# A change to a kernel

A Trainium2 kernel in raw Bass. Each change is traced through the code before it is run; then its result is given, and at the end why.

## The inputs

From the reference program:

~~~python
D_MODEL = 1024
BATCH = 1
SEQ = 1024
DEPTH = 1
ML_WIDTH = D_MODEL // 2
ML_HEADS = 4
ML_HEAD_DIM = ML_WIDTH // ML_HEADS
ML_CHUNK = 128
G_WIDTH = D_MODEL // 4
G_HEADS = 4
G_HEAD_DIM = G_WIDTH // G_HEADS
G_CHUNK = 128
C_WIDTH = D_MODEL // 4
C_GROUPS = 4
CONV_WIDTH = 31
MIX_WIDTH = ML_WIDTH + G_WIDTH + C_WIDTH
P_IN = 4 * ML_WIDTH + 2 * ML_HEADS + 2 * G_WIDTH + 2 * C_WIDTH
N_EXPERTS = 16
N_GROUPS = 4
EXPERTS_PER_GROUP = N_EXPERTS // N_GROUPS
TOP_K = 2
D_EXPERT = D_MODEL // 2
DEEPNORM_ALPHA = (2.0 * DEPTH) ** 0.25
DEEPNORM_BETA = (8.0 * DEPTH) ** -0.25
LN_EPS = 1e-5
kernel_name = "hybrid_mlstm_gmlp_conv_groupmoe_deepnorm"
~~~

The reference program's inputs, by name, type and shape:

~~~text
x: float32 [1, 1024, 1024]
w_in: float32 [1, 1024, 3080]
b_in: float32 [1, 3080]
mlstm_norm_w: float32 [1, 512]
gmlp_norm_w: float32 [1, 256]
gmlp_norm_b: float32 [1, 256]
gmlp_ws: float32 [1, 4, 128, 128]
gmlp_bs: float32 [1, 4, 128]
conv_w: float32 [1, 31, 256]
conv_b: float32 [1, 256]
conv_norm_w: float32 [1, 256]
conv_norm_b: float32 [1, 256]
w_out: float32 [1, 1024, 1024]
ln1_w: float32 [1, 1024]
ln1_b: float32 [1, 1024]
router_w: float32 [1024, 16]
router_b: float32 [16]
w_gate: float32 [1, 16, 1024, 512]
w_up: float32 [1, 16, 1024, 512]
w_down: float32 [1, 16, 512, 1024]
ln2_w: float32 [1, 1024]
ln2_b: float32 [1, 1024]
~~~

## The kernel

This version passes the check below. Parts that the changes do not touch are left out, as marked.

~~~python
from contextlib import ExitStack
import concourse.bass as bass
import numpy as np
from concourse import mybir
F32 = mybir.dt.float32
F32R = mybir.dt.float32r
I32 = mybir.dt.int32
BF16 = mybir.dt.bfloat16
ALU = mybir.AluOpType
AF = mybir.ActivationFunctionType
AX = mybir.AxisListType
P = 128
# ... lines 13 to 15 left out
T = SEQ // P
# ... lines 17 to 23 left out
NE = 16
# ... lines 25 to 54 left out
def chunk_steps(eng, step, own=None):
# ... lines 56 to 80 left out
    def link(self, ins):
        self.eng.wait_ge(self.sem, self.done(ins))
# ... lines 83 to 87 left out
def hybrid_kernel(nc, x, w_in, b_in, mlstm_norm_w, gmlp_norm_w, gmlp_norm_b, gmlp_ws, gmlp_bs,
# ... lines 89 to 91 left out
    with ctx:
# ... lines 93 to 129 left out
        work = sb("work", [P, NF])
        used = {"a": 0, "b": 0, "c": 0, "d": 0}
        def at(phase, *shape):
            n = int(np.prod(shape))
            o = used[phase]
            used[phase] = o + n
            assert used[phase] <= NF, (phase, used[phase])
            v = work[:, o:o + n]
            if len(shape) == 2:
                v = v.rearrange("p (a b) -> p a b", a=shape[0])
            elif len(shape) == 3:
                v = v.rearrange("p (a b c) -> p a b c", a=shape[0], b=shape[1])
            return v
# ... lines 143 to 149 left out
            o = small_used[0]
            small_used[0] = o + n
            assert o + n <= SMALL, o + n
            v = small[:, o:o + n]
            if len(shape) == 2:
                v = v.rearrange("p (a b) -> p a b", a=shape[0])
            elif len(shape) == 3:
                v = v.rearrange("p (a b c) -> p a b c", a=shape[0], b=shape[1])
            return v
        NC_ = T * HEADS
        uS = sm(NC_)
        w4 = sm(4, NC_)
        logits = sm(T, NE)
        cols = sm(80)
        convw = cols[:, 0:2 * TAPS].rearrange("p (f j) -> p f j", f=2)
        convc = cols[:, 2 * TAPS:2 * TAPS + 6].rearrange("p (i f) -> p i f", i=3)
        bs_col = cols[:, 68:72]
        bq_fm = cols[:, 72:80]
        slot = sm(2, T)
        gatew = sm(2, T)
        st_a = sm(T, 6)
        mv_a = sm(T, 2)
        rs_a = sm(T)
        st_b = sm(HEADS, 6)
        mv_b = sm(HEADS, 2)
        rs_b = sm(HEADS)
        den = sm(HEADS)
        st_c = sm(2, 6)
        mv_c = sm(2)
        rs_c = sm(1)
        mv_f = sm(T, 2)
        rs_f = sm(T)
        shift_f = sm(T)
        rb = sm(NE)
        i_lo = sm(P)
        i_desc = sm(NE)
        i_thr = sm(T - 1)
        i_tok = sm(T)
        tok1 = sb("tile_tokens", [P, 1], I32)[:, :]
        parts = sb("slot_parts", [P, 2, 2, T], I32)
        sloti = sb("slot_index", [P, 2, T], I32)
        tok = sb("token_index", [P, 32], I32)
        ntiles = sb("extra_tiles", [1, 3], I32)
        place = sm(NE // 2)
        b_tm = at("a", 5, 512)
        mlw = at("a", MLW)
        gnw = at("a", 2, GW)
        wsT = at("a", HEADS, P)
        ev = at("a", 4, 512)
        ug = at("a", T, GW)
        gates = at("a", T, 2 * HEADS)
        wsl = ev[:, 2, :].rearrange("p (h n) -> p h n", h=HEADS)
        packed = ev[0:80, 3, 0:P]
        gt = at("a", 10, NC_)
        gT = at("a", 3, P)
        grow = at("a", 5, NC_)
        spare = arena[:, 4096:8192]
        halves = lambda v: v.rearrange("p (h n) -> p h n", h=HEADS)
        XRb = [XR, WR[:, 16384:16384 + 2 * KC * P].rearrange("p (h k n) -> p h k n", h=2, k=KC)]
        def halves(v):
            return v.rearrange("p (h n) -> p h n", h=HEADS)
        kT = at("b", HEADS, P)
        vw = at("b", HEADS, DH + 1)
        num = at("b", HEADS, DH + 1)
        hb0 = at("b", GW)
        nmask = at("b", P)
        used["b"] = 4 * 512
        og0 = at("b", HEADS, DH)
        ha = at("b", HEADS, DH)
        C = at("b", HEADS, DH + 1)
        rw = at("b", KC, NE)
        used["b"] = 5 * 512 + MLW + 2 * GW + HEADS * P
        ln1 = at("b", 2, D)
        kin = [at("b", HEADS, DH), halves(spare[:, 0:MLW])]
        qin = [at("b", HEADS, P), halves(spare[:, MLW:2 * MLW])]
        nm = [at("b", HEADS, P), halves(spare[:, 2 * MLW:3 * MLW])]
        vau = [at("b", HEADS, DH + 1), halves(spare[:, 2304:2304 + HEADS * (DH + 1)])]
        og = [og0, halves(spare[:, 3 * MLW:4 * MLW])]
        hbin = [hb0, spare[:, 4 * MLW:4 * MLW + GW]]
        xin = [rows[:, 0], rows[:, 3]]
# ... lines 230 to 235 stand in the diff
        disp = whole[:, 2 * T * (P + 64):2 * T * (P + 64) + T * NE].rearrange("p (t e) -> p t e", t=T)
        ones_bf = whole[:, 2 * T * (P + 64) + T * NE:2 * T * (P + 64) + T * NE + P]
        stri = whole[:, 2 * T * (P + 64) + T * NE + P:2 * T * (P + 64) + T * NE + 2 * P]
# ... lines 239 to 245 stand in the diff
        hot_tile = at("c", 2 * T, 32)
        tok_sum = at("c", 64)
        packing = at("c", 2, NE // 2)[0:1]
        packed_sum = at("c", 2)[0:1]
        sil = at("d", DE)
        hid = at("d", DE)
        xe = at("d", D)
        ys = at("d", D)
        ln2 = at("d", 2, D)
        last_rows = at("d", D)
        psum = ctx.enter_context(nc.psum_tensor("banks", [P, 8, 512], F32))
        def bank(i):
            return psum[:, i, :]
        def by_rows(v):
            return v.partition_broadcast(P)
        bias_loads = [(b_tm[:, i, 0:w], by_rows(b_in[0, c:c + w])) for i, (c, w) in
                       enumerate(((C_GATE, 2 * HEADS + GW), (C_GV, GW), (C_K, MLW), (C_V, MLW), (C_O, MLW)))]
        first_bias, small_loads = bias_loads[0], bias_loads[1:]
        small_loads += [(wsl, gmlp_ws[0].rearrange("h t s -> t h s")),
                        (mlw, by_rows(mlstm_norm_w[0])), (gnw[:, 0, :], by_rows(gmlp_norm_w[0])), (gnw[:, 1, :], by_rows(gmlp_norm_b[0])),
                        (packed[0:TAPS, :], conv_w[0, :, 0:P]), (packed[TAPS:2 * TAPS, :], conv_w[0, :, P:CW]),
                        (packed[68:72, :], gmlp_bs[0]),
                        (packed[72:76, :], b_in[0, C_Q:C_Q + MLW].rearrange("(f p) -> f p", p=P)),
                        (packed[76:80, :], b_in[0, C_CA:C_CA + 2 * CW].rearrange("(f p) -> f p", p=P)),
                        (rb, by_rows(router_b))]
        small_loads += [(packed[62 + 2 * i:64 + 2 * i, :], v[0].rearrange("(f p) -> f p", p=P)) for i, v in enumerate((conv_b, conv_norm_w, conv_norm_b))]
        SMALL_LOADS = len(small_loads)
        st_full = [sem(f"stage{i}_loaded") for i in range(UNITS)]
        small_in, bias_in = sem("small_loaded"), sem("first_bias_loaded")
        made = sem("constants_made")
        xt_ready, xt_hi, xt_lo = sem("x_transposed"), sem("x_hi"), sem("x_lo")
        w_hi, w_lo, w_free = sem("weights_hi"), sem("weights_lo"), sem("weights_used")
        proj_done, proj_read = sem("projected"), sem("projection_read")
        act_done = sem("projection_activated")
        og_ready = sem("output_gate_ready")
        ev_out = [sem(f"spill{i}_stored") for i in range(4)]
        dve_own, act_own = sem("dve_own"), sem("act_own")
        ws_ready, ws_read = sem("ws_transposed"), sem("ws_copied")
        gv_stats, gv_rstd, z_ready, z_mixed, hb_ready, hb_out = (
            sem(n) for n in ("gv_stats", "gv_rstd", "z_ready", "z_mixed", "hb_ready", "hb_stored"))
        g_ln, g_logf, g_sums, g_u, g_uT, g_cm, g_back, g_m, g_bc, g_w, g_we, g_wk, g_nmT, g_nm, nm_out = (
            sem(n) for n in ("gate_log", "logf_ready", "gate_sums", "gate_u", "gate_u_transposed",
                             "cummax_ready", "cummax_back", "m_ready", "m_broadcast", "gate_args", "gate_weights",
                             "state_weights", "negM_transposed", "negM_rows", "negM_stored"))
        cv_sum, cv_mid, cv_sq, cv_var, cv_rstd, cv_norm, cv_done = (
            sem(n) for n in ("conv_sums", "conv_centred", "conv_squares", "conv_variance", "conv_rstd",
                             "conv_normed", "conv_branch_done"))
        kq_in, v_in, nm_in, og_hb_in, x_in = (
            [sem(f"{n}_loaded{b}") for b in range(2)] for n in ("kq", "v", "negM", "gate_hb", "x"))
        fin_std, fin_norm = sem("ln2_deviation"), sem("ln2_normed")
        y_summed, taps_done = sem("out_projection_summed"), sem("taps_done")
        ones_col = sem("value_ones_column")
        kT_ps, kT_sb, nm_masked, e_sb, st_ps, pt_sb, ii_ps, inter_sb, num_sb, vw_sb, state_ps, c_sb = (
            sem(n) for n in ("k_transposed", "kT_copied", "negM_masked", "decays_ready", "scores_ready",
                             "weighted_scores_ready", "numerators_ready", "inter_scaled", "numerators_summed",
                             "weighted_v_ready", "state_products_ready", "state_updated"))
        h_stats, h_std, ha_ready, hT_ps, xr_hi, xr_lo, y_half = (
            sem(n) for n in ("head_stats", "head_deviation", "ha_ready", "h_transposed", "h_hi", "h_lo", "out_projected"))
        r_stats, r_std, x1_ready, x1_out, x1T_ps, x1T_sb, lg_ps, lg_read = (
            sem(n) for n in ("ln1_stats", "ln1_deviation", "x1_ready", "x1_stored", "x1_transposed", "x1T_copied",
                             "logits_ready", "logits_read"))
        ln1_in, ln2_in = sem("ln1_rows_loaded"), sem("ln2_rows_loaded")
        rt_exp, dispatch_ready, rank_ps, hot_ready, tok_ps, tok_ready = (
            sem(n) for n in ("router_exp", "dispatch_ready", "ranks_ready", "one_hots_ready", "tokens_summed", "tokens_ready"))
        xw_hi, xw_lo, xw_used = sem("expert_hi"), sem("expert_lo"), sem("expert_units_used")
        idx_ready, xe_in, xeT_ps, xe_hi, xe_lo = (
            sem(n) for n in ("tile_tokens_ready", "rows_gathered", "rows_transposed", "rows_hi", "rows_lo"))
        y_fill = sem("unused_rows_filled")
        gate_ps, up_ps, sil_sb, hid_sb, hidT_ps, hr_hi, hr_lo, y_ps, y_sb, y_out = (
            sem(n) for n in ("gate_ready", "up_ready", "silu_ready", "hidden_ready", "hidden_transposed", "hidden_hi",
                             "hidden_lo", "down_ready", "down_copied", "down_stored"))
        x1_back, y_in, stored = ([sem(f"{n}{i}") for i in range(SETS)] for n in ("x1_reloaded", "expert_rows_gathered", "stored"))
        x1_scaled, fin_stats, fin_rstd, scaled_ready, out_ready = (
            sem(n) for n in ("x1_scaled", "ln2_stats", "ln2_rstd", "ln2_scaled", "result_ready"))
        block = ctx.enter_context(nc.Block())
        waits_passed = sem("waits_passed")
        def wait_apart(eng, signal, count):
            eng.wait_ge(signal, count)
            eng.sem_inc(waits_passed, 1)
        def staged_unit(n):
# ... lines 326 to 349 left out
        def each_tile(eng, regs, body, own=None):
            g_reg, low, high = (eng.alloc_register(f"{regs}_{n}") for n in ("tile", "counts", "later_counts"))
            eng.reg_mov(g_reg, 0)
            for i, reg in enumerate((low, high)):
                eng.reg_mov(reg, eng.value_load(ntiles[0:1, i:i + 1], min_val=0, max_val=WORD))
# ... lines 355 to 379 left out
        def sp_experts(sp):
# ... lines 381 to 388 left out
            tiles = sp.value_load(ntiles[0:1, 2:3], min_val=NE, max_val=TILES_MAX)
            filled = sp.alloc_register("filled")
            sp.reg_mov(filled, 0)
            with sp.Fori(tiles, TILES_MAX + 1) as i:
                j = sp.snap(i, min_val=NE, max_val=TILES_MAX)
                sp.dma_start(y_dram[bass.ds(j * P, P), :].rearrange("p (k n) -> p k n", k=KC),
                             ones[:, :].unsqueeze(1).to_broadcast([P, KC, P])).then_inc(y_fill, 16)
# ... lines 396 to 418 left out
        def pool_experts(pool, own):
# ... lines 420 to 450 left out
            for t in range(T):
# ... lines 452 to 454 left out
                pool.tensor_tensor(final(t, 0), final(t, 0), ln2[:, 1, :], ALU.add).then_inc(out_ready, 1)
        def pe_experts(pe):
# ... lines 457 to 466 left out
            for i in range(2 * T):
                last = pe.matmul(bank(2)[:, 0:64], hot_lo[:, i, :], hot_hi[:, i, :], start=(i == 0), stop=(i == 2 * T - 1))
# ... lines 469 to 512 left out
                    if last_tile and f < FC - 1:
                        last.then_inc(xw_used, 1)
                last.then_inc(y_ps, 1)
            transpose_rows(0)
            each_tile(pe, "pe", body)
        def act_experts(act, own):
            act.wait_ge(lg_read, PRIMED + T)
            act.activation(rt[:, 0], logits, AF.Exp, scale=-1.0).then_inc(rt_exp, 1)
            def split_hi(e, u, before):
                act.wait_ge(st_full[u], (e + (BEFORE[u] + 1)) * 16)
                if before:
                    wait_unit_used(act, u, *before)
                act.activation(unit_split(u, 0), unit_slot(u), AF.Copy).then_inc(xw_hi, 1)
            act.wait_ge(y_half, 2 * T)
            for u in range(8):
                split_hi(0, u, None)
            def rows_hi(j):
                act.wait_ge(xeT_ps, j + 1)
                act.activation(XR[:, 0], psum[:, 4:6, :].rearrange("p a (k n) -> p (a k) n", n=P), AF.Copy).then_inc(xe_hi, 1)
            rows_hi(0)
            for u in range(8, UNITS):
                split_hi(0, u, None)
            def hidden_hi(g, a):
                act.wait_ge(hidT_ps, 2 * g + a + 1)
                act.activation(HR[:, 0, 2 * a:2 * a + 2], bank(hidT_bank[a])[:, 0:DH2].rearrange("p (f n) -> p f n", f=2), AF.Copy).then_inc(hr_hi, 1)
            def body(e, g, last_tile, more):
                def split(*units):
                    if last_tile and more:
                        for u in units:
                            split_hi(e + 1, u, (e, g))
                act.wait_ge(gate_ps, g + 1)
                act.activation(sil, bank(0), AF.Silu).then_inc(sil_sb, 1)
                split(0, 1, 2)
                hidden_hi(g, 0)
                split(3)
                hidden_hi(g, 1)
                act.wait_ge(up_ps, 2 * g + 2)
                rows_hi(g + 1)
                split(4, 5, 6)
                act.wait_ge(y_ps, g + 1)
                act.wait_ge(y_out, PRIMED + g * 16)
                act.activation(ys, psum[:, 2:4, :].rearrange("p a n -> p (a n)"), AF.Copy).then_inc(y_sb, 1)
                act.wait_ge(y_sb, PRIMED + g + 1)
                act.dma_start(y_dram[bass.ds(g * P, P), :], ys).then_inc(y_out, 16)
                split(7, 8, 9, 10, 11)
            each_tile(act, "act", body, own)
            def scale_x1(t):
                act.wait_ge(x1_back[t % SETS], 16 * (t // SETS + 1))
                act.activation(final(t, 2), final(t, 2), AF.Copy, scale=ALPHA).then_inc(x1_scaled, 1)
            scale_x1(0)
            scale_x1(1)
            for t in range(T):
                act.wait_ge(fin_stats, t + 1)
                act.activation(rs_f[:, t:t + 1], mv_f[:, t, 1:2], AF.Sqrt, bias=LN_EPS).then_inc(fin_std, 1)
                if t + 2 < T:
                    scale_x1(t + 2)
                act.wait_ge(fin_rstd, t + 1)
                act.activation(final(t, 1), final(t, 2), AF.Identity, scale=rs_f[:, t:t + 1], bias=shift_f[:, t:t + 1]).then_inc(fin_norm, 1)
        def dve_experts(dve, own):
            def rtv(i):
                return rt[:, i]
            def grp(v):
                return v.rearrange("p t (g e) -> p (t g) e", g=NG)
            def over(v, n):
                return v.unsqueeze(2).to_broadcast([P, T, n])
            dve.tensor_copy(ones_bf, ones[:, :])
            dve.tensor_tensor(stri, tri[:, :], ident[:, :], ALU.subtract)
            dve.wait_ge(rt_exp, 1)
            dve.wait_ge(small_in, 16 * SMALL_LOADS)
            own.link(dve.tensor_scalar(rtv(0), rtv(0), 1.0, None, ALU.add))
            own.link(dve.reciprocal(rtv(0), rtv(0)))
            own.link(dve.tensor_tensor(rtv(1), rtv(0), rb.unsqueeze(1).to_broadcast([P, T, NE]), ALU.add))
            v = grp(rtv(1))
            dve.tensor_tensor(pairs[:, :, 0:3], v[:, :, 0:3], v[:, :, 1:4], ALU.add)
            dve.tensor_tensor(pairs[:, :, 3:5], v[:, :, 0:2], v[:, :, 2:4], ALU.add)
            own.link(dve.tensor_tensor(pairs[:, :, 5:6], v[:, :, 0:1], v[:, :, 3:4], ALU.add))
            own.link(dve.tensor_reduce(gsc.rearrange("p t g -> p (t g)"), pairs, AX.X, ALU.max))
            def first_max(dst, src, desc, n):
                own.link(dve.tensor_reduce(mx, src, AX.X, ALU.max))
                own.link(dve.tensor_tensor(dst, src, over(mx, n), ALU.is_equal))
# ... lines 593 to 598 stand in the diff
            own.link(dve.tensor_scalar(gsel, gsel, 1.0, -NEG, ALU.subtract, ALU.mult))
            own.link(dve.tensor_tensor(grp(rtv(2)), grp(rtv(2)), gflat.unsqueeze(2).to_broadcast([P, T * NG, EG]), ALU.add))
            first_max(rtv(3), rtv(2), i_desc, NE)
            own.link(dve.scalar_tensor_tensor(rtv(2), rtv(3), -3.0e38, rtv(2), ALU.mult, ALU.add))
            first_max(rtv(4), rtv(2), i_desc, NE)
            dve.tensor_tensor(disp, rtv(3), rtv(4), ALU.add).then_inc(dispatch_ready, 1)
            dve.wait_ge(rank_ps, 1)
            own.link(dve.tensor_copy(cnt[:, 0, :], bank(1)[:, 0:NE]))
# ... lines 607 to 626 stand in the diff
            own.link(dve.tensor_copy(partf, parts[:, :, :, :]))
            dve.tensor_tensor(hot_lo, i_lo.unsqueeze(1).to_broadcast([P, 2 * T, P]),
                              partf[:, 0].rearrange("p a t -> p (a t)").unsqueeze(2).to_broadcast([P, 2 * T, P]), ALU.is_equal)
            own.link(dve.tensor_tensor(hot_tile, i_lo[:, 0:32].unsqueeze(1).to_broadcast([P, 2 * T, 32]),
                                       partf[:, 1].rearrange("p a t -> p (a t)").unsqueeze(2).to_broadcast([P, 2 * T, 32]), ALU.is_equal))
            dve.tensor_scalar(hot_hi[:, :, 0:32], hot_tile, i_tok[:, 0:1], None, ALU.mult)
# ... lines 633 to 644 stand in the diff
            def split_lo(e, u):
                dve.wait_ge(xw_hi, e * UNITS + u + 1)
                dve.tensor_tensor(unit_split(u, 1), unit_slot(u), unit_split(u, 0).bitcast(F32), ALU.subtract).then_inc(xw_lo, 1)
            def rows_lo(j):
                dve.wait_ge(xe_hi, j + 1)
                dve.tensor_tensor(XR[:, 1], psum[:, 4:6, :].rearrange("p a (k n) -> p (a k) n", n=P), XR[:, 0].bitcast(F32),
                                  ALU.subtract).then_inc(xe_lo, 1)
            for u in range(6):
                split_lo(0, u)
            rows_lo(0)
            for u in range(6, UNITS):
                split_lo(0, u)
            def hidden(g, a):
                half = slice(a * DH2, (a + 1) * DH2)
                dve.wait_ge(up_ps, 2 * g + a + 1)
                dve.wait_ge(sil_sb, g + 1)
                dve.tensor_tensor(hid[:, half], sil[:, half], bank(up_bank[a])[:, 0:DH2], ALU.mult).then_inc(hid_sb, 1)
            def hidden_lo(g, a):
                dve.wait_ge(hr_hi, 2 * g + a + 1)
                dve.tensor_tensor(HR[:, 1, 2 * a:2 * a + 2], bank(hidT_bank[a])[:, 0:DH2].rearrange("p (f n) -> p f n", f=2),
                                  HR[:, 0, 2 * a:2 * a + 2].bitcast(F32), ALU.subtract).then_inc(hr_lo, 1)
            def body(e, g, last_tile, more):
                def split(*units):
                    if last_tile and more:
                        for u in units:
                            split_lo(e + 1, u)
                split(0)
                hidden(g, 0)
                split(1, 2)
                hidden_lo(g, 0)
                hidden(g, 1)
                split(3)
                hidden_lo(g, 1)
                rows_lo(g + 1)
                split(4, 5, 6, 7, 8, 9, 10, 11)
            each_tile(dve, "dve", body, own)
            def gated(t, i):
                xr = final(t, 2)
                return dve.scalar_tensor_tensor(xr, final(t, i), gatew[:, i, t:t + 1], xr, ALU.mult, ALU.add)
            for t in range(T + 1):
                if t < T:
                    dve.wait_ge(x1_scaled, t + 1)
                    dve.wait_ge(y_in[t % SETS], 32 * (t // SETS + 1))
                    first = own.done(gated(t, 0))
                if t > 0:
                    r = rs_f[:, t - 1:t]
                    dve.wait_ge(fin_std, t)
                    own.link(dve.reciprocal(r, r))
                    dve.scalar_tensor_tensor(shift_f[:, t - 1:t], mv_f[:, t - 1, 0:1], -1.0, r, ALU.mult, ALU.mult).then_inc(fin_rstd, 1)
                if t < T:
                    dve.wait_ge(dve_own, first)
                    own.link(gated(t, 1))
                    for i in range(2):
                        last = dve.bn_stats(st_c[:, i, :], final(t, 2)[:, i * 512:(i + 1) * 512])
                    wait_apart(dve, dve_own, own.done(last))
                    dve.bn_aggr(mv_f[:, t, :], st_c).then_inc(fin_stats, 1)
                if t == 1:
                    dve.wait_ge(ln2_in, 32)
                if t > 0:
                    dve.wait_ge(fin_norm, t)
                    dve.tensor_tensor(final(t - 1, 0), final(t - 1, 1), ln2[:, 0, :], ALU.mult).then_inc(scaled_ready, 1)
        @block.sync
        def _(sp):
            def load_x_tile(t):
                sp.dma_start(stage[:, t, :], x_tiles[t]).then_inc(st_full[t], 16)
            load_x_tile(0)
            n = 0
            for c0, width in GROUPS:
                for u in range(4):
                    if 4 <= n < 12:
                        sp.wait_ge(xt_ready, n % 8 + 1)
                    elif n >= 12:
                        sp.wait_ge(w_lo, n - 8 + 1)
                    sp.dma_start(staged_unit(n)[:, 0:2 * width].rearrange("p (k n) -> p k n", k=2),
                                 win_v[:, 2 * u:2 * u + 2, c0:c0 + width]).then_inc(st_full[staged_slot(n)], 16)
                    n += 1
                if n == 4:
                    for t in range(1, T):
                        load_x_tile(t)
            for k in range(KC):
# ... lines 725 to 779 left out
        def _(pool):
# ... lines 781 to 789 left out
            for i in range(NE // 2):
                pool.memset(place[:, i:i + 1], float(T ** i))
# ... lines 792 to 796 left out
            for dst, src in small_loads:
                pool.dma_start(dst, src).then_inc(small_in, 16)
# ... lines 799 to 801 left out
            def mask(ch):
                v = nm[ch.b]
                pool.wait_ge(nm_in[ch.b], 16 * ch.r + 16)
                pool.tensor_tensor(v, v, nmask.unsqueeze(1).to_broadcast([P, HEADS, P]), ALU.add).then_inc(nm_masked, 1)
            def weigh_v(ch):
# ... lines 807 to 810 left out
                pool.tensor_tensor(vw, vau[b], w4[:, 0, bass.ds(ch.c * HEADS, HEADS)].unsqueeze(2).to_broadcast([P, HEADS, DH + 1]),
                                   ALU.mult).then_inc(vw_sb, 1)
            s = 0
            for g in range(3, 7):
                for j in range(JOBS):
# ... lines 816 to 819 left out
                    if g == 3:
                        dst = q_dram[:, j // 2, (j % 2) * 512:(j % 2) * 512 + 512]
                    else:
                        dst = (k_dram, v_dram, og_dram)[g - 4][j * P:(j + 1) * P, :]
                    pool.dma_start(dst, ev[:, s % 4, :]).then_inc(ev_out[s % 4], 16)
# ... lines 825 to 1038 left out
        def _(act):
# ... lines 1040 to 1126 left out
            def deviation(dst, var, eps, stats, count, signal):
                act.wait_ge(stats, count)
                act.activation(dst, var, AF.Sqrt, bias=eps).then_inc(signal, 1)
# ... lines 1130 to 1175 left out
        def _(dve):
# ... lines 1177 to 1199 left out
            for g in range(2):
                for t in range(T):
# ... lines 1202 to 1207 left out
                    if g == 0:
                        o = 2 * HEADS
                        dve.tensor_tensor(gates[:, t, :], bank(t % 4)[:, 0:o], b_tm[:, 0, 0:o], ALU.add)
                    if n >= 2:
                        dve.wait_ge(act_done, n - 1)
                    dve.tensor_tensor(ev[:, t % 2, 0:GW], bank(t % 4)[:, o:o + GW], b_tm[:, g, o:o + GW], ALU.add).then_inc(proj_read, 1)
# ... lines 1214 to 1229 left out
            def gate_sums():
# ... lines 1231 to 1234 left out
                dve.tensor_tensor(gt[:, 6, :], gt[:, 4, :], uS, ALU.add).then_inc(g_u, 1)
            for j in range(JOBS):
# ... lines 1237 to 1242 left out
                if f >= 2:
                    dve.tensor_scalar(acc[:, f - 2, half * 512:half * 512 + 512], bank(j % 4), bq_fm[:, 4 + f:5 + f], None,
                                      ALU.add).then_inc(proj_read, 1)
                else:
                    dve.wait_ge(act_done, 2 * T + 4)
                    dve.scalar_tensor_tensor(cpad[:, f, TAPS - 1 + half * 512:TAPS - 1 + half * 512 + 512], bank(j % 4),
                                             bq_fm[:, 4 + f:5 + f], acc[:, f, half * 512:half * 512 + 512],
                                             ALU.add, ALU.mult).then_inc(proj_read, 1)
# ... lines 1251 to 1254 left out
            def tap(i):
                for f in range(2):
                    if i == 0:
                        last = dve.tensor_scalar(acc[:, f, :], cpad[:, f, 0:SEQ], convw[:, f, 0:1], convc[:, 0, f:f + 1], ALU.mult, ALU.add)
                    else:
                        last = dve.scalar_tensor_tensor(acc[:, f, :], cpad[:, f, i:i + SEQ], convw[:, f, i:i + 1], acc[:, f, :],
                                                        ALU.mult, ALU.add)
# ... lines 1262 to 1264 left out
            def z_norm():
                dve.wait_ge(gv_rstd, 1)
                for t in range(T):
                    last = dve.tensor_scalar(gvs[:, t, :], gvs[:, t, :], mv_a[:, t, 0:1], rs_a[:, t:t + 1], ALU.subtract, ALU.mult)
                own.link(last)
                own.link(dve.tensor_tensor(gvs, gvs, gnw[:, 0:1, :].to_broadcast([P, T, GW]), ALU.mult))
                dve.tensor_tensor(gvs, gvs, gnw[:, 1:2, :].to_broadcast([P, T, GW]), ALU.add).then_inc(z_ready, 1)
            def cummax():
                dve.wait_ge(g_uT, 1)
                own.link(dve.tensor_tensor_scan(gT[0:NC_, 0, :], gT[0:NC_, 2, :], bank(5)[0:NC_, 128:256], -3.0e38, ALU.add, ALU.max))
                dve.tensor_reduce(gT[0:NC_, 1, 0:1], bank(5)[0:NC_, 256:384], AX.X, ALU.max).then_inc(g_cm, 1)
            def m_scan():
# ... lines 1277 to 1280 left out
                for h in range(HEADS):
                    last = dve.tensor_tensor_scan(grow[0:1, 1, h:NC_:HEADS], gt[0:1, 4, h:NC_:HEADS], grow[0:1, 0, h:NC_:HEADS], 0.0,
                                                  ALU.add, ALU.max)
                own.link(last)
                dve.tensor_copy(grow[0:1, 2, HEADS:NC_], grow[0:1, 1, 0:NC_ - HEADS]).then_inc(g_m, 1)
            def mix_z(h):
                dve.wait_ge(z_mixed, h + 1)
                v = ug[:, :, h * GHD:(h + 1) * GHD]
                dve.scalar_tensor_tensor(v, bank((4, 6, 7, 4)[h]).rearrange("p (t n) -> p t n", t=T), bs_col[:, h:h + 1], v,
                                         ALU.add, ALU.mult).then_inc(hb_ready, 1)
            def gate_args():
# ... lines 1292 to 1295 left out
                own.link(dve.tensor_tensor(gt[:, 5, :], gt[:, 4, :], gt[:, 9, :], ALU.add))
                dve.tensor_tensor(w4[:, 1, :], gt[:, 5, :], gt[:, 8, :], ALU.subtract)
                dve.tensor_tensor(w4[:, 2, :], gt[:, 9, :], gt[:, 7, :], ALU.subtract)
                dve.scalar_tensor_tensor(w4[:, 3, :], gt[:, 3, :], -1.0, gt[:, 7, :], ALU.mult, ALU.subtract)
                dve.tensor_scalar(gt[:, 0, :], gt[:, 7, :], -1.0, None, ALU.mult).then_inc(g_w, 1)
            def weigh_og(j):
                s = j % 4
                dve.wait_ge(act_done, 2 * T + 4 + j + 1)
                dve.tensor_tensor(ev[:, s, :], ev[:, s, :], mlw, ALU.mult).then_inc(og_ready, 1)
            cvr = gvs.rearrange("p t n -> p (t n)").rearrange("p (f n) -> p f n", f=2)
            s, taps = 0, 1
            for g in range(3, 7):
                for j in range(JOBS):
# ... lines 1309 to 1315 left out
                    if g == 3:
                        dve.tensor_scalar(ev[:, s % 4, :], bank(j % 4), bq_fm[:, j // 2:j // 2 + 1], None, ALU.add).then_inc(proj_read, 1)
                    else:
                        dve.tensor_tensor(ev[:, s % 4, :], bank(j % 4), b_tm[:, g - 2, :], ALU.add).then_inc(proj_read, 1)
# ... lines 1320 to 1340 left out
                    if g == 6 and j == 3:
                        dve.wait_ge(g_we, 1)
                        dve.tensor_scalar(w4[:, 0, :], w4[:, 0, :], KSCALE, None, ALU.mult).then_inc(g_wk, 1)
                    if g == 6 and j >= 1:
                        weigh_og(j - 1)
                    if g == 6 and j == 2:
                        dve.wait_ge(cv_sum, 1)
                        for f in range(2):
                            last = dve.scalar_tensor_tensor(acc[:, f, :], psum[:, 6:8, :].rearrange("p a n -> p (a n)"), -1.0 / CW,
                                                            acc[:, f, :], ALU.mult, ALU.add)
                        last.then_inc(cv_mid, 1)
                    if g == 6 and j == 6:
                        dve.wait_ge(cv_rstd, 1)
                        for f in range(2):
                            last = dve.tensor_tensor(acc[:, f, :], acc[:, f, :], cvr[:, 0, :], ALU.mult)
# ... lines 1356 to 1362 left out
            def weigh_scores(ch):
# ... lines 1364 to 1366 left out
                dve.scalar_tensor_tensor(v, bank(1).rearrange("p (h n) -> p h n", h=HEADS), KSCALE, v, ALU.mult, ALU.mult).then_inc(pt_sb, 1)
            def residual1(ch, half):
# ... lines 1369 to 1371 left out
                dve.scalar_tensor_tensor(v, v, ALPHA, bank(6 + half), ALU.mult, ALU.add).then_inc(y_summed, 1)
# ... lines 1373 to 1378 left out
            def norm1(ch):
# ... lines 1380 to 1382 left out
                own.link(dve.tensor_scalar(v, v, mv_c[:, 0:1], rs_c, ALU.subtract, ALU.mult))
            def scale1(ch):
                v = xin[ch.b]
                dve.wait_ge(ln1_in, 48)
                own.link(dve.tensor_tensor(v, v, ln1[:, 0, :], ALU.mult))
                dve.wait_ge(x1_out, PRIMED + 16 * ch.c)
                dve.wait_ge(x1T_ps, PRIMED + ch.c)
                dve.tensor_tensor(x1s, v, ln1[:, 1, :], ALU.add).then_inc(x1_ready, 1)
            def sum_numerators(ch):
                dve.wait_ge(inter_sb, ch.c + 1)
                for i in range(2):
                    v = num[:, 2 * i:2 * i + 2, :]
                    last = dve.tensor_tensor(v, psum[:, 2 + i, 0:2 * (DH + 1)].rearrange("p (h n) -> p h n", h=2), v, ALU.add)
                last.then_inc(num_sb, 1)
            def update_state(ch):
                dve.wait_ge(state_ps, ch.c + 1)
                for h in range(HEADS):
                    o = (h % 2) * (DH + 1)
                    last = dve.scalar_tensor_tensor(C[:, h, :], C[:, h, :], w4[:, 1, bass.ds(ch.c * HEADS + h, 1)],
                                                    psum[:, 4 + h // 2, o:o + DH + 1], ALU.mult, ALU.add)
                last.then_inc(c_sb, 1)
            def divide(ch):
                dve.wait_ge(num_sb, ch.c + 1)
                d = num[:, :, DH:DH + 1]
                own.link(dve.scalar_tensor_tensor(den.unsqueeze(2), d, -1.0, d, ALU.mult, ALU.max))
# ... lines 1408 to 1411 left out
                own.link(dve.tensor_tensor(ha, num[:, :, 0:DH], den.unsqueeze(2).to_broadcast([P, HEADS, DH]), ALU.mult))
# ... lines 1413 to 1418 left out
            def finish_h(ch):
                dve.wait_ge(h_std, ch.c + 1)
                own.link(dve.reciprocal(rs_b, rs_b))
                for h in range(HEADS):
                    last = dve.tensor_scalar(ha[:, h, :], ha[:, h, :], mv_b[:, h, 0:1], rs_b[:, h:h + 1], ALU.subtract, ALU.mult)
                own.link(last)
                dve.wait_ge(og_hb_in[ch.b], 32 * ch.r + 32)
                dve.tensor_tensor(ha, ha, og[ch.b], ALU.mult).then_inc(ha_ready, 1)
            def read_logits(ch):
                dve.wait_ge(lg_ps, PRIMED + ch.c + 1)
                dve.tensor_copy(logits[:, bass.ds(ch.c, 1), :], bank(2)[:, 0:NE].unsqueeze(1)).then_inc(lg_read, 1)
# ... lines 1430 to 1488 left out
~~~

## The check

Each version is built for the chip and then run in the instruction-level simulator with its race detector on. The run must end, and the outputs must be finite and agree with the reference within bounds. A version can fail by a data race, a semaphore race, a deadlock, NaN or inf, wrong values, a read of memory that it has not written, or a refusal by the build. The simulator fills memory that was never written with NaN and refuses most reads of bytes that still belong to an earlier tile.

## Change 1, to the kernel above

~~~diff
--- before.py
+++ after.py
@@ -230,6 +230,8 @@
         x1s, x1T = rows[:, 1], rows[:, 2]
         rt = work[:, 0:5 * T * NE].rearrange("p (i t e) -> p i t e", i=5, t=T)
         used["c"] = 5 * T * NE
+        both = at("c", 2, T * NE)
+        mx = at("c", T)
         whole = arena[:, 12352:14400].bitcast(BF16)
         hot_lo = whole[:, 0:2 * T * P].rearrange("p (i n) -> p i n", n=P)
         hot_hi = whole[:, 2 * T * P:2 * T * (P + 64)].rearrange("p (i n) -> p i n", n=64)
@@ -239,7 +241,6 @@
         pairs = at("c", T * NG, 6)
         gsc = at("c", T, NG)
         gsel = at("c", T, NG)
-        mx = at("c", T)
         cnt = at("c", 5, NE)
         more_than = at("c", NE, T - 1)
         partf = at("c", 2, 2, T)
@@ -593,6 +594,10 @@
                 own.link(dve.tensor_tensor(dst, dst, desc.unsqueeze(1).to_broadcast([P, T, n]), ALU.mult))
                 own.link(dve.tensor_reduce(mx, dst, AX.X, ALU.max))
                 own.link(dve.tensor_tensor(dst, dst, over(mx, n), ALU.is_equal))
+            def of_both(dst, i):
+                own.link(dve.tensor_tensor(both, rt[:, 3:5].rearrange("p a t e -> p a (t e)"),
+                                           rt[:, i:i + 1].rearrange("p a t e -> p a (t e)").to_broadcast([P, 2, T * NE]), ALU.mult))
+                own.link(dve.tensor_reduce(dst.rearrange("p a t -> p (a t)"), both.rearrange("p a (t e) -> p (a t) e", t=T), AX.X, ALU.add))
             first_max(gsel, gsc, i_desc[:, NE - NG:NE], NG)
             gflat = gsel.rearrange("p t g -> p (t g)")
             own.link(dve.tensor_tensor(grp(rtv(2)), grp(rtv(1)), gflat.unsqueeze(2).to_broadcast([P, T * NG, EG]), ALU.mult))
@@ -607,20 +612,13 @@
             own.link(dve.tensor_tensor(more_than, cnt[:, 0:1, :].rearrange("p a e -> p (a e)").unsqueeze(2).to_broadcast([P, NE, T - 1]),
                                        i_thr.unsqueeze(1).to_broadcast([P, NE, T - 1]), ALU.is_gt))
             own.link(dve.tensor_reduce(cnt[:, 1, :], more_than, AX.X, ALU.add))
-            own.link(dve.tensor_tensor(packing, cnt[0:1, 1, :].rearrange("p (a e) -> p a e", a=2), place[0:1].unsqueeze(1).to_broadcast([1, 2, NE // 2]), ALU.mult))
-            own.link(dve.tensor_reduce(packed_sum, packing, AX.X, ALU.add))
-            dve.tensor_copy(ntiles[0:1, 0:2], packed_sum)
             own.link(dve.tensor_scalar(cnt[:, 2, :], cnt[:, 1, :], 1.0, float(P), ALU.add, ALU.mult))
-            dve.memset(cnt[:, 4, :], 0.0)
-            own.link(dve.memset(hot_lo[:, 0, :], 0.0))
+            own.link(dve.memset(cnt[:, 4, :], 0.0))
             own.link(dve.tensor_tensor_scan(cnt[:, 3, :], cnt[:, 2, :], cnt[:, 4, :], 0.0, ALU.add, ALU.add))
-            dve.tensor_scalar(ntiles[0:1, 2:3], cnt[0:1, 3, NE - 1:NE], 1.0 / P, None, ALU.mult)
             own.link(dve.tensor_tensor(cnt[:, 4, :], cnt[:, 3, :], cnt[:, 2, :], ALU.subtract))
             own.link(dve.tensor_tensor(rtv(1), bank(0)[:, 0:T * NE].rearrange("p (t e) -> p t e", t=T),
                                        cnt[:, 4:5, :].to_broadcast([P, T, NE]), ALU.add))
-            for i in range(2):
-                own.link(dve.tensor_tensor(rtv(2), rtv(3 + i), rtv(1), ALU.mult))
-                own.link(dve.tensor_reduce(slot[:, i, :], rtv(2), AX.X, ALU.add))
+            of_both(slot, 1)
             own.link(dve.tensor_copy(sloti[:, :, :], slot))
             own.link(dve.tensor_scalar(parts[:, 0], sloti[:, :, :], P - 1, None, ALU.bitwise_and))
             own.link(dve.tensor_scalar(parts[:, 1], sloti[:, :, :], 7, None, ALU.logical_shift_right))
@@ -633,12 +631,15 @@
             for i in range(2):
                 last = dve.tensor_tensor(hot_hi[:, i * T:(i + 1) * T, 32:64], hot_tile[:, i * T:(i + 1) * T, :], over(i_lo[:, 0:T], 32), ALU.mult)
             last.then_inc(hot_ready, 1)
+            own.link(dve.tensor_tensor(packing, cnt[0:1, 1, :].rearrange("p (a e) -> p a e", a=2),
+                                       place[0:1].unsqueeze(1).to_broadcast([1, 2, NE // 2]), ALU.mult))
+            own.link(dve.tensor_reduce(packed_sum, packing, AX.X, ALU.add))
+            dve.tensor_copy(ntiles[0:1, 0:2], packed_sum)
+            dve.tensor_scalar(ntiles[0:1, 2:3], cnt[0:1, 3, NE - 1:NE], 1.0 / P, None, ALU.mult)
             dve.wait_ge(tok_ps, 1)
             own.link(dve.tensor_copy(tok_sum, bank(2)[:, 0:64]))
             dve.scalar_tensor_tensor(tok[:, :], tok_sum[:, 32:64], float(P), tok_sum[:, 0:32], ALU.mult, ALU.add).then_inc(tok_ready, 1)
-            for i in range(2):
-                own.link(dve.tensor_tensor(rtv(2), rtv(3 + i), rtv(0), ALU.mult))
-                own.link(dve.tensor_reduce(gatew[:, i, :], rtv(2), AX.X, ALU.add))
+            of_both(gatew, 0)
             own.link(dve.tensor_tensor(mx, gatew[:, 0, :], gatew[:, 1, :], ALU.add))
             own.link(dve.reciprocal(mx, mx))
             own.link(dve.tensor_tensor(gatew, gatew, mx.unsqueeze(1).to_broadcast([P, 2, T]), ALU.mult))
~~~

### Trace

1. The hunks, in order.
 - Layout: `both = at("c", 2, T * NE)` and `mx = at("c", T)` are placed right after `rt`. The old `mx` line goes, so `pairs` and all later "c" buffers move.
 - A helper `of_both(dst, i)` is added: one multiply into `both`, one reduce into `dst`, both linked.
 - In the count section the `packing`/`packed_sum`/`ntiles` lines leave, the memset of `hot_lo[:, 0, :]` goes, and the memset of `cnt[:, 4, :]` is linked. The slot loop becomes `of_both(slot, 1)`.
 - After `hot_ready` the packing lines and both `ntiles` writes return, before `dve.wait_ge(tok_ps, 1)`.
 - The gate weight loop becomes `of_both(gatew, 0)`.

2. Offsets in `work`, in floats per partition, with T=8, NE=16 and NG=4. `rt` is 0-640, each `rtv` taking 128. New: `both` 640-896, `mx` 896-904, `pairs` 904-1096, `gsc` 1096-1128, `gsel` 1128-1160, `cnt` 1160-1240, `more_than` 1240-1352, `partf` 1352-1384, `hot_tile` 1384-1896, `tok_sum` 1896-1960, `packing` 1960-1976, `packed_sum` 1976-1978. The old end was 1722. Phase "b" already sets `used["b"]` to 2560+512+512+512 = 4096 and places `ln1` above it under the same assert, so NF is not in doubt.

3. Do the moved buffers meet phase "b" data still in use? Phase "b" holds `kT` 0-512, `vw` 512-1028, `num` 1028-1544, `hb0` 1544-1800, `nmask` 1800-1928, then `og0` from 2048. The newly covered span is 1722-1978: the tail of `hb0`, `nmask` and a gap. `nmask` is read by Pool in `mask(ch)`, whose result signals `nm_masked`. For chunk 7 that feeds the decays, the scores, the projected rows and finally the logits. ACT waits `act.wait_ge(lg_read, PRIMED + T)` and DVE waits `rt_exp`. `hb0` serves even chunks, last chunk 6, which precedes the same signal. The router section starts behind both.

4. Do they meet phase "d" data written early? `sil` is 0-512, `hid` 512-1024, `xe` 1024-2048, `ys` 2048-3072, `ln2` from 3072. The "c" end of 1978 stays below `ys` and `ln2`. The sensitive one is `xe`, filled by a gather DMA as soon as token indices exist, while DVE is still computing gate weights.

5. After `tok_ready` the printed DVE lines touch `rtv(0)`, `rtv(3)`, `rtv(4)`, `both`, `mx` and `gatew`. `both` ends at 896 and `mx` at 904, both below 1024. Had `mx` stayed after `gsel`, it would lie at 1152-1160, inside `xe`. The new placement avoids that.

6. `cnt`, `hot_tile`, `tok_sum`, `packing` and `packed_sum` now lie in `xe`. Their last uses are: `hot_tile` at `hot_ready`; `cnt`, `packing` and `packed_sum` in the moved lines; `tok_sum` in the instruction that carries `.then_inc(tok_ready, 1)`. A gather needs `tok`, which that instruction writes, so its increment comes after every such read. VectorE is strict FIFO in the Trainium skill's PSUM page, and a linked copy stands between the `ntiles` writes and the signal.

7. Can ACT write `sil` over `rtv(0)` or `rtv(3)` while `of_both(gatew, 0)` reads them? ACT waits `gate_ps`, which needs matmuls over the low parts. Those come from `split_lo(0, u)` and `rows_lo(0)`, later in DVE's program than the gate weights. `hid`, over `rtv(4)`, `both` and `mx`, is written by DVE after linked reads. The order is the old one.

8. `of_both` shapes. `rt[:, 3:5]` becomes [128, 2, 128]. `rt[:, i:i + 1]` becomes [128, 1, 128] and broadcasts over a size-1 dim to [128, 2, 128], as `gnw[:, 0:1, :]` does elsewhere. `both` is [128, 2, 128]. In the reduce, "p a (t e) -> p (a t) e" merges a (stride 128) with t (8 × stride 16 = 128), giving [128, 16, 16]. The output is 16 contiguous fp32. All operands are fp32 SBUF starting at partition 0, legal for VectorE.

9. Values. Plane a is `rtv(3+a) * rtv(i)`, summed over e, as the loop did. For slots, `rtv(1)` has just been written under a link. For gates, `rtv(0)` still holds the sigmoid: no printed line writes it between. `rtv(2)` is no longer written there and nothing printed reads it later. The second write of `both` follows the linked reduce of the first.

10. The removed dummy memset. The skill's vector page says a same-engine read after write needs a semaphore. The scan reads `cnt[:, 4, :]`, formerly covered by the link on the `hot_lo` memset behind it. Now `own.link(dve.memset(cnt[:, 4, :], 0.0))` waits for the write itself. `hot_lo[:, 0, :]` loses no initial value, since the `is_equal` instruction writes all 16 planes before `hot_ready`.

11. Moved reads. `cnt[:, 1, :]` and `cnt[:, 3, :]` are written under links and not overwritten; later writes go to rows 2 and 4. `packing` is linked before the reduce and `packed_sum` before the copy, so no stale read arises. `place` comes from Pool memsets, as before.

12. Who reads `ntiles`, and behind what? The writes used to precede `hot_ready`; now they follow it and precede `tok_ready`. A reader guarded only by `hot_ready` would race.
 - ACT reaches `each_tile` after `rows_hi(0)`, which waits `xeT_ps`; that follows transposed gathered rows, hence `tok`.
 - PE runs `transpose_rows(0)` first, which needs gathered rows; its body is left out.
 - DVE reads its own writes after many linked instructions, the first being the `tok_sum` copy.
 - Pool's lines are left out, though its tile work needs `tok`.
 - SP does `sp.value_load(ntiles[0:1, 2:3], ...)`. The lines before it, 381 to 388, are left out, so its wait cannot be read. This stays open, with no printed line showing a fault.

13. Deadlock: `hot_ready` is signalled before the added work and `tok_ps` is waited for after it. The added waits are only on `dve_own`, from instructions already issued.

14. Weighing: the layout, shapes, values and links hold. The riskiest new access is `both`/`mx` after `tok_ready` beside the gather into `xe`; ending at 904 against 1024 closes it, by `both = at("c", 2, T * NE)` and `mx = at("c", T)` right after `rt`. The remaining risk is SP's unseen wait before `ntiles`, which would be a data race. The forecast is a pass.

Verdict before the run: it passes the check (chance of passing: 84 in 100).

### Result

The version passed the check.

## Why change 1 passed

A near version failed with a data race:

~~~text
RaceCondition: Single-core race (core 0)
WRITE(work) without proper synchronization with prior op WRITE(work) that updates rows_gathered to 16, but this WRITE only waited on rows_gathered >= 0. The prior op is SDMA packets on SWDGE queue 0 (qPoolDynamic) engines 0,1,2,3,4,5,6,7,8,9,10,11,12,13,14,15 (#51 on engine 0).
Prior Instruction I-648 :  PL DMACopy out=[dt.float32@work_set+1024:[[9130, 128], [1, 1024]]] in=[dt.float32@x1_scratch_set:[[1024, 1024], [1, 1024]], dt.int32@tile_tokens_set:[[1, 128], [1, 1]], R[Pool_last_index_646]] queue=qPoolDynamic mode=Copy oob_is_err=True cce_op=AluOpType.bypass single_packet=False ant_dge_precooked=False  update:S[rows_gathered]+=16
[cut]
~~~

From that version to this one:

~~~diff
--- before.py
+++ after.py
@@ -232,4 +232,5 @@
         used["c"] = 5 * T * NE
         both = at("c", 2, T * NE)
+        mx = at("c", T)
         whole = arena[:, 12352:14400].bitcast(BF16)
         hot_lo = whole[:, 0:2 * T * P].rearrange("p (i n) -> p i n", n=P)
@@ -241,5 +242,4 @@
         gsc = at("c", T, NG)
         gsel = at("c", T, NG)
-        mx = at("c", T)
         cnt = at("c", 5, NE)
         more_than = at("c", NE, T - 1)
~~~

The riskiest place is scratch that DVE still writes after `tok_ready`, because the gather into `xe` may then already be running. `xe` is floats 1024-2048 of `work`. After that signal DVE writes `both`, `mx` and `gatew`, and `gatew` is in `small`. With `mx = at("c", T)` directly after `both`, these lie at 640-896 and 896-904, below 1024.

In the near version `mx` followed `gsel`. `both` (256 floats) pushed `pairs` to 896-1088, `gsc` to 1088-1120, `gsel` to 1120-1152 and `mx` to 1152-1160, inside `xe`. The message names I-648, a gather writing `work_set+1024`, 1024 floats per partition. It also names a later WRITE to `work` that "only waited on rows_gathered >= 0". That write's name is cut. It is likely `own.link(dve.tensor_tensor(mx, gatew[:, 0, :], gatew[:, 1, :], ALU.add))` or the reciprocal after it, since moving `mx` alone removed the failure.

In the kernel before the change `mx` stood after `gsel` too, but at 896-904, because nothing lay between `rt` and `pairs`.

The deciding rule comes from the message and the layout in the code: a write over a DMA's destination after the signal that releases the DMA must be ordered with that DMA's completion, or lie elsewhere.

On a chip. No chip run of this version is shown, and a pass in the simulator leaves that open.

The trace in hindsight. The forecast was right. Step 5 decided it, naming the placement that fails, "it would lie at 1152-1160, inside `xe`", and the near run bears this out. The offsets of step 2 recount correctly, from the old end of 1722 to the new end of 1978. Step 6 leaves out `more_than`, `partf` and the parts of `pairs`, `gsc` and `gsel` above 1024, whose last uses also come before `tok_ready`. Step 12 left SP's wait before `ntiles` open on left-out lines. The pass settles that for the simulator. PE's body and Pool's tile work rested on left-out lines as well.

To carry over. When a new buffer is inserted into an overlaid scratch layout, recompute every shifted offset, and check each buffer still written after the signal that releases a DMA against that DMA's destination range.
